# A change to a kernel

A Trainium2 kernel in Tile for eight cores. Each change is traced through the code before it is run; then its result is given, and at the end why.

## The inputs

From the reference program:

~~~python
D_MODEL = 2048
BATCH = 1
SEQ = 1024
DEPTH = 1
HEAD_DIM = 64
N_HEADS_DIL = 12
DIL_PATTERNS = ((128, 1), (512, 4), (2048, 16))
DIL_BLOCK = 128
N_HEADS_GLA = 4
GLA_DK = 128
GLA_DV = 256
GLA_GATE_RANK = 16
GLA_TAU = 16.0
GLA_CHUNK = 64
N_HEADS_MEM = 4
MEM_LEN = 256
REL_BUCKETS = 32
REL_MAX_DIST = 2048
EPS = 1e-6
NEG_INF = -1e30
D_DIL = N_HEADS_DIL * HEAD_DIM
D_GLA_K = N_HEADS_GLA * GLA_DK
D_GLA_V = N_HEADS_GLA * GLA_DV
D_MEM = N_HEADS_MEM * HEAD_DIM
D_MIX = D_DIL + D_GLA_V + D_MEM
IN_SIZES = (D_DIL, D_DIL, D_DIL,
            D_GLA_K, D_GLA_K, D_GLA_V,
            GLA_GATE_RANK,
            D_MEM,
            D_MIX)
D_IN_PROJ = sum(IN_SIZES)
IN_SPLIT_IDX = tuple(int(i) for i in np.cumsum(IN_SIZES)[:-1])
kernel_name = "hybrid_dilated_gla_memory_block"
_drawn_inputs = setup_float32
def setup_float32(seed: int = 0) -> dict:
    key = jax.random.key(0)
    ks = jax.random.split(key, 12)
    nrm = lambda k, shape, s: jax.random.normal(k, shape, jnp.float32) * s
    return {
        "x": nrm(ks[0], (BATCH, SEQ, D_MODEL), 1.0),
        "mem": nrm(ks[1], (BATCH, MEM_LEN, D_MODEL), 1.0),
        "norm_pre_w": 1.0 + nrm(ks[2], (DEPTH, D_MODEL), 0.02),
        "w_in": nrm(ks[3], (DEPTH, D_MODEL, D_IN_PROJ), D_MODEL ** -0.5),
        "rel_bias": nrm(ks[4], (REL_BUCKETS, N_HEADS_DIL), 0.1),
        "w_gla_gate2": nrm(ks[5], (DEPTH, GLA_GATE_RANK, D_GLA_K), GLA_GATE_RANK ** -0.5),
        "b_gla_gate": nrm(ks[6], (DEPTH, D_GLA_K), 0.1),
        "gla_norm_w": 1.0 + nrm(ks[7], (DEPTH, GLA_DV), 0.02),
        "mem_norm_w": 1.0 + nrm(ks[8], (DEPTH, D_MODEL), 0.02),
        "w_mem_kv": nrm(ks[9], (DEPTH, D_MODEL, 2 * D_MEM), D_MODEL ** -0.5),
        "w_out": nrm(ks[10], (DEPTH, D_MIX, D_MODEL), D_MIX ** -0.5),
        "norm_post_w": 1.0 + nrm(ks[11], (DEPTH, D_MODEL), 0.02),
    }
def setup_float32(seed=0):
    import zlib
    import numpy as np
    out = dict(_drawn_inputs(seed))
    spreads = {}
    factors = {'rel_bias': 6.885, 'gla_norm_w': 4.005, 'mem_norm_w': 8.0, 'norm_post_w': 4.111}
    for name, (base, spread) in spreads.items():
        noise = np.random.default_rng([zlib.crc32(name.encode()), seed]).standard_normal(out[name].shape)
        drawn = base * np.exp(spread * noise) if base else spread * noise
        out[name] = __import__('jax').numpy.asarray(drawn.astype(out[name].dtype))
    for name, factor in factors.items():
        out[name] = (out[name] * factor).astype(out[name].dtype)
    return out
def setup_inputs():
    return {k: jnp.asarray(v).astype(jnp.bfloat16) for k, v in setup_float32(0).items()}
~~~

## The kernel

This version passes the check below. Parts that the changes do not touch are left out, as marked.

~~~python
import math
import ml_dtypes
import numpy as np
from concourse import bass, mybir
from concourse.libnrt import (
    TRN2_NUM_CORES_PER_NODE,
    PhysicalAddress,
    get_dma_mask_from_physical,
    logical_to_physical_core_id,
)
from concourse.kernels.custom_comms.operand import DstId, remote_transfer
BF16 = mybir.dt.bfloat16
# ... lines 13 to 15 left out
AX = mybir.AxisListType
# ... lines 17 to 19 left out
NH = 3
# ... lines 21 to 55 left out
        logical_to_physical_core_id(lg, node, trn_type="TRN2")
        for lg in range(TRN2_NUM_CORES_PER_NODE)
    ]
def transfer(arm, rank, mask, sem, src, dst):
    lg = arm.logical - arm.logical % 8 + rank
    base = arm.pa.phys - arm.pa.phys % TRN2_NUM_CORES_PER_NODE
# ... lines 62 to 73 left out
def legal_mask(arm, rank):
    lg = arm.logical - arm.logical % 8 + rank
# ... lines 76 to 87 left out
def kernel(tc, ins, outs):
    nc = tc.nc
    out = outs[0]
    V, S, T, G = nc.vector, nc.scalar, nc.tensor, nc.gpsimd
# ... lines 92 to 94 left out
    d, da = nc.sync.dma_start, nc.scalar.dma_start
    ds = bass.ds
    ident_d = nc.inline_tensor(np.eye(128, dtype=ml_dtypes.bfloat16), name="ident_c")
# ... lines 98 to 111 left out
    with (
        tc.sbuf_pool(name="sb", bufs=1) as sb,
        tc.psum_pool(name="acc", bufs=3) as accp,
        tc.psum_pool(name="tmp", bufs=5) as tmpp,
    ):
        def acc(name, shape=(128, 512), dt=F32):
            return accp.tile(list(shape), dt, name=name, tag="acc")
# ... lines 119 to 135 stand in the diff
        Wq = sb.tile([128, 16, 320], BF16, name="Wq", tag="A", bufs=2)
        Wv = sb.tile([128, 16, 512], BF16, name="Wv", tag="w16")
        Wqk = sb.tile([128, 16, 256], BF16, name="Wqk", tag="Wqk")
        Wg = sb.tile([128, 16, 576], BF16, name="Wg")
        Wm = sb.tile([128, 16, 128], BF16, name="Wm", tag="row", bufs=4)
        xr = [sb.tile([128, 2048], BF16, name=f"xr{t}", tag="row", bufs=4) for t in range(4)]
        def load_v(k0):
            ks = slice(k0, k0 + 8)
            d(out=Wv[:, ks, 0:256], in_=W[:, ks, ds(3328 + 256 * p, 256)])
            d(out=Wv[:, ks, 256:512], in_=W[:, ks, ds(1536 + 192 * p, 256)])
# ... lines 146 to 155 stand in the diff
            d(out=Wk[:, ks, 64:320], in_=W[:, ks, ds(768 + 192 * p, 256)])
            d(out=Wk[:, ks, 0:64], in_=W[:, ks, 4352:4416])
        for k0 in (0, 8):
            ks = slice(k0, k0 + 8)
            d(out=Wq[:, ks, 0:64], in_=W[:, ks, ds(4368 + 64 * p, 64)])
            d(out=Wq[:, ks, 64:320], in_=W[:, ks, ds(192 * p, 256)])
        eps = sb.tile([128, 1], F32, name="eps")
        V.memset(eps[:], EPS)
        onesm = sb.tile([128, 512], BF16, name="onesm")
        G.memset(onesm[:], 1.0)
        reset = sb.tile([128, 512], BF16, name="reset")
        G.memset(reset[:], 1.0)
        G.memset(reset[:, 0:512:64], 0.0)
        vrow = sb.tile([128, 4, 384], BF16, name="vrow")
        vph = sb.tile([128, 4, 384], BF16, name="vph")
        G.memset(vrow[:], 1.0)
        G.memset(vph[:], 1.0)
# ... lines 173 to 206 stand in the diff
        cmask = cst[:, 512:640].unsqueeze(1).to_broadcast([128, 4, 128])
        rt = sb.tile([128, 2], F32, name="rt")
        d(out=rt[:], in_=rt_d[ds(pid, 1), :, :].rearrange("o q c -> (o q) c"))
        g2w = sb.tile([16, 128], BF16, name="g2w")
        da(out=g2w[:], in_=ins["w_gla_gate2"][0])
        mr = []
        for t in range(2):
            mt_ = sb.tile([128, 2048], BF16, name=f"mr{t}", tag="row", bufs=4)
            d(out=mt_[:], in_=mem[0, 128 * t : 128 * t + 128, :])
# ... lines 216 to 223 stand in the diff
            ja = sb.tile([128, 1024], BF16, name=f"ja_{tag}", tag="PT", bufs=2)
            jv = sb.tile([128, 1024], BF16, name=f"jv_{tag}", tag="PT", bufs=2)
            S.activation(out=ja[:], in_=row[:, 0:1024], func=AF.Square, accum_out=ss[:, 0:1])
            V.tensor_tensor_reduce(
                out=jv[:], in0=row[:, 1024:2048], in1=row[:, 1024:2048], scale=1.0, scalar=0.0,
                op0=ALU.mult, op1=ALU.add, accum_out=ss[:, 1:2],
            )
            rstd = sb.tile([128, 2], F32, name=f"rstd_{tag}")
# ... lines 232 to 241 stand in the diff
                for i in range(8):
                    k = 8 * g + i
                    T.transpose(pt[:, i, :], xr[t][:, 128 * k : 128 * k + 128], ident[:])
                if g == 0:
                    V.tensor_tensor(
                        out=xT[:, 0:8, ts_], in0=pt[:], in1=nwb[:, 0:8].unsqueeze(2).to_broadcast([128, 8, 128]), op=ALU.mult
                    )
                else:
                    for i in range(8):
                        S.activation(out=xT[:, 8 + i, ts_], in_=pt[:, i, :], func=AF.Copy, scale=nvec[:, 8 + i : 9 + i])
        gv = sb.tile([128, 4, 256], BF16, name="gv")
        kglr = sb.tile([128, 512], BF16, name="kglr")
        k12 = sb.tile([128, 512], BF16, name="k12")
        qz = [sb.tile([128, 512], BF16, name=f"qz{h}") for h in range(4)]
        qb = [sb.tile([128, 512], BF16, name=f"qb{h}") for h in range(3)]
# ... lines 257 to 262 left out
        krz = sb.tile([128, 2, 4, 128], BF16, name="krz")
        G.memset(krz[64:128, 0], 0.0)
        G.memset(krz[0:64, 1], 0.0)
        rk12 = sb.tile([128, 512], BF16, name="rk12")
        rk0 = sb.tile([128, 512], BF16, name="rk0")
# ... lines 268 to 270 left out
        def mm(o, l, r, k):
            T.matmul(o, l, r, start=(k == 0), stop=(k == 15))
        def full(W_, c0, name):
            ps = acc(name)
# ... lines 275 to 280 stand in the diff
                V.tensor_scalar(
                    out=qb[h][HP[h], :].rearrange("q (b c j) -> q b j c", b=4, c=4),
                    in0=ps[HP[h], :].rearrange("q (b j c) -> q b j c", b=4, c=4),
                    scalar1=0.125, scalar2=None, op0=ALU.mult,
                )
# ... lines 286 to 322 stand in the diff
            J = sb.tile([128, 8], F32, name=f"J{h}", tag="J", bufs=3)
            for c in range(4):
                cs = slice(32 * c, 32 * c + 32)
                V.tensor_tensor(out=J[cs, 0:4], in0=Mn[cs, 0:4], in1=mp[cs, :, 4 + c], op=ALU.min)
                V.tensor_tensor(out=J[cs, 4:8], in0=Mn[cs, 4:8], in1=mp[cs, :, c], op=ALU.min)
            P = sb.tile([128, 8, 256], BF16, name=f"P{h}", tag="P", bufs=2)
# ... lines 329 to 344 stand in the diff
        sg = [sb.tile([128, 512], BF16, name=f"sg{i}") for i in range(4)]
        def finish_head(ob, olo, mi, name):
            rd_ = sb.tile([128, 512], F32, name=f"rd_{name}", tag="rden", bufs=2)
# ... lines 348 to 356 stand in the diff
                i = u % 4
                if u < 4:
                    od = ob[:, 128 * i : 128 * i + 128].rearrange("q (j c) -> q c j", c=4)
                    vs = (rvl[:, hv] if i == 0 else vrow[:, i - 1, hv], vrow[:, i, hv])
                else:
                    od = ob[:, i:512:4]
                    vs = (rvph[:, i, hv], vph[:, i, hv])
                for s_ in range(2):
                    T.matmul(
                        od, vs[s_], PT[:, u, s_, :],
                        start=(u == 1 and s_ == 0), stop=(u == 7 and s_ == 1),
# ... lines 368 to 382 stand in the diff
            shared_outs=[rk12[:], rk0[:], rvph[:], rvl[:], rst[:]],
            sems=3,
            alternate_barrier_sems=True,
        )
        cc = e1.__enter__()
        def pair_send(sem, items):
            for arm in tc.SwitchCoreId([POOL], n=128):
# ... lines 390 to 493 stand in the diff
            else:
# ... lines 495 to 527 stand in the diff
            held(out=wo[:, 4 * j, :], in_=w_out[0, ds(192 * pj + 64, 128), cols])
            held(out=wo[0:64, 4 * j + 1, :], in_=w_out[0, ds(1792 + 64 * pj, 64), cols])
            held(out=wo[64:128, 4 * j + 1, :], in_=w_out[0, ds(192 * pj, 64), cols])
# ... lines 531 to 537 stand in the diff
            T.matmul(ap_[:, sl], kt[:, sl], qt[:, sl], start=True, stop=True, skip_group_check=True)
        at = sb.tile([128, 512], BF16, name="at")
        V.tensor_tensor(
# ... lines 541 to 546 stand in the diff
        sq = [sb.tile([128, 512], BF16, name=f"sq{i}", tag="th", bufs=2) for i in range(2)]
        for i in range(2):
            dv = slice(128 * i, 128 * i + 128)
            for t in range(4):
                sl = slice(128 * t, 128 * t + 128)
                T.matmul(go[i][:, sl], gv[:, t, dv], at[:, sl], start=(t == 0), stop=False, skip_group_check=True)
            for n in range(1, 8):
                sl = slice(64 * n, 64 * n + 64)
# ... lines 555 to 581 stand in the diff
        fin3 = [sb.tile([128, 2048], BF16, name=f"fin3{r}", tag="row", bufs=4) for r in range(2)]
        f0, f1 = (sb.tile([128, 2, 2048], BF16, name=f"fin{t}", tag="A", bufs=2) for t in range(2))
        f2 = sb.tile([128, 2, 2048], BF16, name="fin2", tag="Wqk")
# ... lines 585 to 592 left out
        def quad_send(sem, src, dst, acquire):
            for arm in tc.SwitchCoreId([POOL], n=512):
                me = arm.logical % 8
                peers = {j: 2 * ((me // 2) ^ j) + me % 2 for j in (1, 2, 3)}
                masks = spread(arm, peers.values())
                cc.remote_dma_fused([
                    transfer(arm, k, masks[k], cc.sems[sem], src, dst(j)) for j, k in peers.items()
# ... lines 600 to 616 stand in the diff
        yr = sb.tile([128, 4], F32, name="yr")
        yw = {}
        def yk(t, j, i, first=False, last=False):
            src = (md if i < 2 else mg)[:, i % 2, :] if j == 0 else (rd if i < 2 else rg)[:, j - 1, i % 2, :]
            T.matmul(ys[t][:], src[:, 128 * t : 128 * t + 128], wo[:, 4 * j + i, :], start=first, stop=last)
        def norm_send(t):
            tr = sb.tile([128, 1], F32, name=f"tr{t}", tag="nm", bufs=4)
# ... lines 624 to 642 left out
            jk = sb.tile([128, 512], BF16, name=f"jk{t}", tag="th", bufs=2)
# ... lines 644 to 660 left out
        part(0, DA, last=True)
        finish_rows(0)
        part(1, DA, last=True)
        finish_rows(1)
        part(2, MB)
        part(2, DA, last=True)
        finish_rows(2)
        ys.append(acc("y3"))
        part(3, GL, first=True)
        part(3, MB)
# ... lines 671 to 676 stand in the diff
                for r in range(2):
                    for c in range(2):
                        r0 = 512 * r + 128 * t + 64 * c
                        d(out=out[0, r0 : r0 + 64, :], in_=fin[r][t][64 * c : 64 * c + 64, :])
~~~

## The check

Each version is built for the chip and then run in the instruction-level simulator with its race detector on. The run must end, and the outputs must be finite and agree with the reference within bounds. A version can fail by a data race, a semaphore race, a deadlock, NaN or inf, wrong values, a read of memory that it has not written, or a refusal by the build. The simulator fills memory that was never written with NaN and refuses most reads of bytes that still belong to an earlier tile. Tile gives a tile its slot at its first write; tiles of one tag take their slots in the order in which the code first writes them, while other ready work may be reordered; a deadlock over slots is found when the kernel is built.

## Change 1, to the kernel above

~~~diff
--- before.py
+++ after.py
@@ -119,17 +119,18 @@
         def tmp(shape, dt, name):
             return tmpp.tile(shape, dt, name=name, tag="tmp")
         S.preload_act_table_set("natural_log_exp_and_others")
+        gd = nc.gpsimd.dma_start
+        vecs = sb.tile([35, 128], BF16, name="vecs")
+        gd(out=vecs[0:16, :], in_=ins["norm_pre_w"][0].rearrange("(k p) -> k p", p=128))
+        gd(out=vecs[16:32, :], in_=ins["mem_norm_w"][0].rearrange("(k p) -> k p", p=128))
+        gd(out=vecs[32:34, :], in_=ins["gla_norm_w"][0].rearrange("(k p) -> k p", p=128))
+        gd(out=vecs[34:35, :], in_=ins["b_gla_gate"][:, :])
+        ident = sb.tile([128, 128], BF16, name="ident")
+        da(out=ident[:], in_=ident_d[:, :])
         rb = sb.tile([32, 3], BF16, name="rb")
         da(out=rb[:], in_=ins["rel_bias"][:, :])
         tab = sb.tile([35, 768], BF16, name="tab", tag="rden", bufs=2)
         da(out=tab[:], in_=tab_d[:, :])
-        ident = sb.tile([128, 128], BF16, name="ident")
-        da(out=ident[:], in_=ident_d[:, :])
-        vecs = sb.tile([35, 128], BF16, name="vecs")
-        da(out=vecs[0:16, :], in_=ins["norm_pre_w"][0].rearrange("(k p) -> k p", p=128))
-        da(out=vecs[16:32, :], in_=ins["mem_norm_w"][0].rearrange("(k p) -> k p", p=128))
-        da(out=vecs[32:34, :], in_=ins["gla_norm_w"][0].rearrange("(k p) -> k p", p=128))
-        da(out=vecs[34:35, :], in_=ins["b_gla_gate"][:, :])
         W = w_in[0].rearrange("(k q) c -> q k c", q=128)
         WM = w_mem[0].rearrange("(k q) c -> q k c", q=128)
         Wk = sb.tile([128, 16, 320], BF16, name="Wk", tag="A", bufs=2)
@@ -146,10 +147,10 @@
         def load_x(t):
             d(out=xr[t][:], in_=x[0, 128 * t : 128 * t + 128, :])
         load_x(0)
+        load_x(1)
         load_v(0)
-        load_x(1)
+        load_x(2)
         load_v(8)
-        load_x(2)
         load_x(3)
         for k0 in (0, 8):
             ks = slice(k0, k0 + 8)
@@ -173,34 +174,36 @@
         mvx = sb.tile([128, 2, 128], BF16, name="mvx")
         G.memset(mvx[:], 1.0)
         nvec = sb.tile([128, 35], F32, name="nvec")
-        vp = tmp([128, 35], BF16, "vp")
-        T.transpose(vp[:], vecs[:], ident[0:35, 0:35])
-        V.tensor_copy(out=nvec[:], in_=vp[:])
+        nwb = sb.tile([128, 16], BF16, name="nwb")
         bg = nvec[:, 34:35]
-        nwb = sb.tile([128, 16], BF16, name="nwb")
-        V.tensor_copy(out=nwb[:], in_=nvec[:, 0:16])
+        def columns():
+            vp = tmp([128, 35], BF16, "vp")
+            T.transpose(vp[:], vecs[:], ident[0:35, 0:35])
+            V.tensor_copy(out=nvec[:], in_=vp[:])
+            V.tensor_copy(out=nwb[:], in_=nvec[:, 0:16])
         rbx = sb.tile([35, 3, 32], BF16, name="rbx")
-        V.memset(rbx[:], 1.0)
-        V.tensor_copy(out=rbx[0:32, :, :], in_=rb[:].unsqueeze(2).to_broadcast([32, 3, 32]))
+        G.memset(rbx[:], 1.0)
         bsrc = sb.tile([32, 2, 3, 384], F32, name="bsrc", tag="st")
-        for pt_ in range(2):
-            for h in range(NH):
-                bp = tmp([32, 384], F32, f"bp{pt_}{h}")
-                T.matmul(bp[:], rbx[:, h, :], tab[:, 384 * pt_ : 384 * pt_ + 384], start=True, stop=True)
-                if h == 1:
-                    S.copy(out=bsrc[:, pt_, h, :], in_=bp[:])
-                else:
-                    V.tensor_copy(out=bsrc[:, pt_, h, :], in_=bp[:])
-        pitch = 6 * 384
-        bd = nc.dram_tensor("bias_scratch", [32, pitch], F32, kind="Internal")
-        d(out=bd[:, :], in_=bsrc[:].rearrange("q a b c -> q (a b c)"))
-        base = bd[:, :]
         bias1 = sb.tile([128, 3, 256], F32, name="bias1")
         bias23 = sb.tile([128, 3, 256], F32, name="bias23")
-        for c in range(4):
-            pr = slice(32 * c, 32 * c + 32)
-            d(out=bias1[pr, :, :], in_=bass.AP(base.tensor, 127 - c, [[pitch - 4, 32], [384, 3], [1, 256]]))
-            d(out=bias23[pr, :, :], in_=bass.AP(base.tensor, 3 * 384 + 127 - 32 * c, [[pitch - 1, 32], [384, 3], [1, 256]]))
+        def bias_tiles():
+            V.tensor_copy(out=rbx[0:32, :, :], in_=rb[:].unsqueeze(2).to_broadcast([32, 3, 32]))
+            for pt_ in range(2):
+                for h in range(NH):
+                    bp = tmp([32, 384], F32, f"bp{pt_}{h}")
+                    T.matmul(bp[:], rbx[:, h, :], tab[:, 384 * pt_ : 384 * pt_ + 384], start=True, stop=True)
+                    if h == 1:
+                        S.copy(out=bsrc[:, pt_, h, :], in_=bp[:])
+                    else:
+                        V.tensor_copy(out=bsrc[:, pt_, h, :], in_=bp[:])
+            pitch = 6 * 384
+            bd = nc.dram_tensor("bias_scratch", [32, pitch], F32, kind="Internal")
+            d(out=bd[:, :], in_=bsrc[:].rearrange("q a b c -> q (a b c)"))
+            base = bd[:, :]
+            for c in range(4):
+                pr = slice(32 * c, 32 * c + 32)
+                d(out=bias1[pr, :, :], in_=bass.AP(base.tensor, 127 - c, [[pitch - 4, 32], [384, 3], [1, 256]]))
+                d(out=bias23[pr, :, :], in_=bass.AP(base.tensor, 3 * 384 + 127 - 32 * c, [[pitch - 1, 32], [384, 3], [1, 256]]))
         cst = sb.tile([128, 640], BF16, name="cst")
         d(out=cst[:], in_=cst_d[:, :])
         selt = cst[:, 0:512].rearrange("q (s c) -> q s c", s=4)
@@ -216,8 +219,6 @@
             mr.append(mt_)
         d(out=Wm[:, :, 0:64], in_=WM[:, :, ds(64 * p, 64)])
         d(out=Wm[:, :, 64:128], in_=WM[:, :, ds(256 + 64 * p, 64)])
-        d(out=Wqk[:, :, 0:128], in_=W[:, :, ds(2816 + 128 * p, 128)])
-        d(out=Wqk[:, :, 128:256], in_=W[:, :, ds(2304 + 128 * p, 128)])
         gnw = nvec[:, 32:34]
         def rms_rows(row, tag):
             ss = sb.tile([128, 2], F32, name=f"ss_{tag}")
@@ -232,10 +233,12 @@
             V.tensor_scalar(out=rstd[:, 0:1], in0=ss[:, 1:2], scalar1=1.0 / 2048, scalar2=EPS, op0=ALU.mult, op1=ALU.add)
             S.activation(out=rstd[:, 1:2], in_=ss[:, 0:1], func=AF.Ln, scale=1.0 / 2048, bias=rstd[:, 0:1])
             S.activation(out=rstd[:, 1:2], in_=rstd[:, 1:2], func=AF.Exp, scale=-0.5)
-            V.tensor_scalar(out=row[:], in0=row[:], scalar1=rstd[:, 1:2], scalar2=None, op0=ALU.mult)
+            for c0 in (0, 1024):
+                V.tensor_scalar(
+                    out=row[:, c0 : c0 + 1024], in0=row[:, c0 : c0 + 1024], scalar1=rstd[:, 1:2], scalar2=None, op0=ALU.mult
+                )
         xT = sb.tile([128, 16, 512], BF16, name="xT")
         def xtile(t):
-            rms_rows(xr[t], f"x{t}")
             ts_ = slice(128 * t, 128 * t + 128)
             for g in range(2):
                 pt = tmp([128, 8, 128], BF16, f"xtp{t}{g}")
@@ -275,6 +278,33 @@
             for k in range(16):
                 mm(ps[:], W_[:, k, c0 : c0 + 128], xT[:, k, :], k)
             return ps
+        jobs, due, made = [], [], set()
+        def job(W_, c0, name, done):
+            ps = []
+            def step(k):
+                if k == 0:
+                    ps.append(acc(name))
+                mm(ps[0][:], W_[:, k, c0 : c0 + 128], xT[:, k, :], k)
+                if k == 15:
+                    done(ps[0])
+            jobs.extend((step, k) for k in range(16))
+        def later(n, fn):
+            due.append([n, fn])
+        def tick():
+            for e in due:
+                e[0] -= 1
+            for e in [e for e in due if e[0] <= 0]:
+                due.remove(e)
+                e[1]()
+        def fill(n):
+            for _ in range(n):
+                if jobs:
+                    step, k = jobs.pop(0)
+                    step(k)
+                tick()
+        def until(i):
+            while i not in made:
+                fill(1)
         def qevac(ps, h):
             S.activation(out=qz[h][HP[h], :], in_=ps[HP[h], :], func=AF.Copy, scale=0.125)
             if h < 3:
@@ -286,37 +316,43 @@
         def ph(ap, c):
             return ap[:, c:512:4]
         heads, lg = {}, {}
-        def qk(h):
-            kh, rkh = (kglr, rk0) if h == 0 else (k12, rk12)
+        def qk_begin(h):
             L = sb.tile([128, 8, 256], F32, name=f"L{h}", tag="A", bufs=2)
             M = sb.tile([128, 8], F32, name=f"M{h}", tag="M", bufs=3)
-            for pair in ((1, 2), (3, 0), (4, 5), (6, 7)):
-                lpp = tmp([128, 2, 256], F32, f"lp{h}{pair[0]}")
-                for i, u in enumerate(pair):
-                    lp = lpp[:, i, :]
-                    if u < 4:
-                        lw = qb[h][:, 128 * u : 128 * u + 128]
-                        if u == 0:
-                            T.matmul(lp[:, 0:128], lw, rkh[:, 384:512], start=True, stop=True, skip_group_check=True)
-                            T.matmul(lp[:, 128:256], lw, kh[:, 0:128], start=True, stop=True, skip_group_check=True)
-                        else:
-                            T.matmul(lp, lw, kh[:, 128 * u - 128 : 128 * u + 128], start=True, stop=True, skip_group_check=True)
+            lg[h] = L, M
+        def qk(h, pi):
+            kh, rkh = (kglr, rk0) if h == 0 else (k12, rk12)
+            if pi == 0:
+                qk_begin(h)
+            L, M = lg[h]
+            pair = ((1, 2), (3, 0), (4, 5), (6, 7))[pi]
+            lpp = tmp([128, 2, 256], F32, f"lp{h}{pair[0]}")
+            for i, u in enumerate(pair):
+                lp = lpp[:, i, :]
+                if u < 4:
+                    lw = qb[h][:, 128 * u : 128 * u + 128]
+                    if u == 0:
+                        T.matmul(lp[:, 0:128], lw, rkh[:, 384:512], start=True, stop=True, skip_group_check=True)
+                        T.matmul(lp[:, 128:256], lw, kh[:, 0:128], start=True, stop=True, skip_group_check=True)
                     else:
-                        c = u - 4
-                        lw = ph(qz[h], c)
-                        T.matmul(lp[:, 0:128], lw, ph(rkh, c), start=True, stop=True, skip_group_check=True)
-                        T.matmul(lp[:, 128:256], lw, ph(kh, c), start=True, stop=True, skip_group_check=True)
-                for i, u in enumerate(pair):
-                    bt = bias23[:, h, :] if u > 3 else (bias1m if u == 0 else bias1)[:, h, :]
-                    V.tensor_tensor_reduce(
-                        out=L[:, u, :], in0=lpp[:, i, :], in1=bt, scale=1.0, scalar=-3e38,
-                        op0=ALU.add, op1=ALU.max, accum_out=M[:, u : u + 1],
-                    )
-            lg[h] = L, M
+                        T.matmul(lp, lw, kh[:, 128 * u - 128 : 128 * u + 128], start=True, stop=True, skip_group_check=True)
+                else:
+                    c = u - 4
+                    lw = ph(qz[h], c)
+                    T.matmul(lp[:, 0:128], lw, ph(rkh, c), start=True, stop=True, skip_group_check=True)
+                    T.matmul(lp[:, 128:256], lw, ph(kh, c), start=True, stop=True, skip_group_check=True)
+            for i, u in enumerate(pair):
+                bt = bias23[:, h, :] if u > 3 else (bias1m if u == 0 else bias1)[:, h, :]
+                V.tensor_tensor_reduce(
+                    out=L[:, u, :], in0=lpp[:, i, :], in1=bt, scale=1.0, scalar=-3e38,
+                    op0=ALU.add, op1=ALU.max, accum_out=M[:, u : u + 1],
+                )
+        def maxima(h):
+            Mn = sb.tile([128, 8], BF16, name=f"Mn{h}", tag="Mn", bufs=3)
+            V.tensor_scalar(out=Mn[:], in0=lg[h][1][:], scalar1=-1.0, scalar2=None, op0=ALU.mult)
+            lg[h] += (Mn,)
         def soften(h):
-            L, M = lg[h]
-            Mn = sb.tile([128, 8], BF16, name=f"Mn{h}", tag="Mn", bufs=3)
-            V.tensor_scalar(out=Mn[:], in0=M[:], scalar1=-1.0, scalar2=None, op0=ALU.mult)
+            L, _, Mn = lg[h]
             mp = tmp([128, 4, 8], F32, f"mp{h}")
             for b in range(4):
                 T.matmul(mp[:, b, :], selt[:, b, :], Mn[:], start=True, stop=True, skip_group_check=True)
@@ -329,16 +365,16 @@
             for u in range(8):
                 S.activation(out=P[:, u, :], in_=L[:, u, :], func=AF.Exp, bias=J[:, u : u + 1])
             heads[h] = P
-        def weights(h):
+        pts = {}
+        def weights(h, g):
             P = heads[h]
-            PT = sb.tile([128, 8, 2, 128], BF16, name=f"PT{h}", tag="PTh", bufs=2)
-            for g in range(2):
-                pp = tmp([128, 4, 2, 128], BF16, f"pp{h}{g}")
-                for i in range(4):
-                    for s_ in range(2):
-                        T.transpose(pp[:, i, s_, :], P[:, 4 * g + i, 128 * s_ : 128 * s_ + 128], ident[:])
-                V.tensor_copy(out=PT[:, 4 * g : 4 * g + 4], in_=pp[:])
-            heads[h] = PT
+            if g == 0:
+                pts[h] = sb.tile([128, 8, 2, 128], BF16, name=f"PT{h}", tag="PTh", bufs=2)
+            pp = tmp([128, 4, 2, 128], BF16, f"pp{h}{g}")
+            for i in range(4):
+                for s_ in range(2):
+                    T.transpose(pp[:, i, s_, :], P[:, 4 * g + i, 128 * s_ : 128 * s_ + 128], ident[:])
+            V.tensor_copy(out=pts[h][:, 4 * g : 4 * g + 4], in_=pp[:])
         mg = sb.tile([128, 2, 512], BF16, name="mg")
         md = sb.tile([128, 2, 512], BF16, name="md")
         on = [sb.tile([128, 512], BF16, name=f"on{i}") for i in range(2)]
@@ -348,9 +384,9 @@
             ov, dv = slice(olo, olo + 64), slice(64 - olo, 128 - olo)
             S.activation(out=rd_[ov, :], in_=ob[dv, :], func=AF.Ln)
             S.activation(out=rd_[ov, :], in_=rd_[ov, :], func=AF.Exp, scale=-1.0)
-            V.tensor_tensor(out=on[mi][ov, :], in0=ob[ov, :], in1=rd_[ov, :], op=ALU.mult)
+            later(5, lambda: V.tensor_tensor(out=on[mi][ov, :], in0=ob[ov, :], in1=rd_[ov, :], op=ALU.mult))
         def values(h):
-            PT = heads[h]
+            PT = pts[h]
             ob = tmp([128, 512], F32, f"ob{h}")
             hv = slice(128 * h, 128 * h + 128)
             for u in (1, 2, 3, 0, 4, 5, 6, 7):
@@ -368,15 +404,21 @@
                         skip_group_check=True,
                     )
             finish_head(ob, 0 if h == 1 else 64, 0 if h else 1, f"h{h}")
-        def vtile(t):
-            vb = acc(f"v{t}")
-            for k in range(16):
+        vbs = {}
+        def vpart(t, k0, k1):
+            if k0 == 0:
+                vbs[t] = acc(f"v{t}")
+            vb = vbs[t]
+            for k in range(k0, k1):
                 mm(vb[:, 0:448], xT[:, k, 128 * t : 128 * t + 128], Wv[:, k, 0:448], k)
+        def vout(t):
+            vb = vbs[t]
             V.tensor_copy(out=vrow[:, t, 64:192], in_=vb[:, 256:384])
             V.tensor_copy(out=vrow[:, t, 320:384], in_=vb[:, 384:448])
-            S.copy(out=gv[:, t, :], in_=vb[:, 0:256])
+            last = S.copy(out=gv[:, t, :], in_=vb[:, 0:256])
             d(out=vph[32 * t : 32 * t + 32, :, 64:192], in_=vrow[:, t, 64:192])
             d(out=vph[32 * t : 32 * t + 32, :, 320:384], in_=vrow[:, t, 320:384])
+            return last
         states = sb.tile([128, 8, 256], BF16, name="states")
         e1 = tc.collective(
             replica_groups=[list(range(8))],
@@ -390,104 +432,206 @@
                 mate = (arm.logical % 8) ^ 1
                 cc.remote_dma_fused([transfer(arm, mate, m, cc.sems[sem], a, b) for m, a, b in items])
             cc.wait_inc(cc.sems[sem], 16, acquire=[b for _, _, b in items])
-        for t in range(4):
-            xtile(t)
-            vtile(t)
+        ENG = {mybir.EngineType.PE, mybir.EngineType.DVE, mybir.EngineType.Activation, mybir.EngineType.Pool}
+        order = tc.manual_schedule(engines=ENG)
+        order.__enter__()
+        warm = sb.tile([128, 512], BF16, name="warm", tag="th", bufs=2)
+        V.memset(warm[:], 0.5)
+        wp = tmp([128, 512], F32, "wp")
+        for _ in range(12):
+            T.matmul(wp[:], warm[:, 0:128], warm[:], start=True, stop=True)
+        rms_rows(xr[0], "x0")
+        columns()
+        xtile(0)
+        rms_rows(xr[1], "x1")
+        xtile(1)
+        vpart(0, 0, 8)
+        bias_tiles()
+        vpart(1, 0, 8)
+        rms_rows(xr[2], "x2")
+        xtile(2)
+        vpart(2, 0, 8)
+        vpart(0, 8, 16)
+        rms_rows(xr[3], "x3")
+        vout(0)
+        vpart(1, 8, 16)
+        vout(1)
+        xtile(3)
+        vpart(2, 8, 16)
+        vout(2)
+        vpart(3, 0, 16)
+        v_copy = vout(3)
+        rms_rows(mr[0], "m0")
         wo = sb.tile([128, 16, 512], BF16, name="wo", tag="w16")
         memT = [sb.tile([128, 8, 256], BF16, name=f"memT{i}", tag="row", bufs=4) for i in range(2)]
-        for t in range(2):
-            rms_rows(mr[t], f"m{t}")
-        t3 = full(Wk, 0, "t3")
-        S.copy(out=kglr[:], in_=t3[:])
-        t1 = full(Wk, 128, "t1")
-        key_copy = V.tensor_copy(out=k12[:], in_=t1[:])
-        pair_send(0, [(0x00FF, k12[:], rk12[:]), (0xFF00, kglr[:], rk0[:])])
+        def gf(name):
+            return sb.tile([128, 512], F32, name=name, tag="gf", bufs=4)
+        def keys0(ps):
+            S.copy(out=kglr[:], in_=ps[:])
+        def keys12(ps):
+            nonlocal key_copy
+            key_copy = V.tensor_copy(out=k12[:], in_=ps[:])
+            pair_send(0, [(0x00FF, k12[:], rk12[:]), (0xFF00, kglr[:], rk0[:])])
+        key_copy = None
+        kt, qt, qf = (sb.tile([128, 512], BF16, name=n) for n in ("kt", "qt", "qf"))
+        dks = 128 ** -0.5
+        def queries0(ps):
+            qevac(ps, 0)
+            qevac(ps, 3)
+        def queries12(ps):
+            qevac(ps, 1)
+            qevac(ps, 2)
+        def gla_k(ps):
+            V.tensor_tensor(out=kt[:], in0=ps[:], in1=enb[:], op=ALU.mult)
+        def gla_q(ps):
+            V.scalar_tensor_tensor(out=qt[:], in0=ps[:], scalar=dks, in1=eb[:], op0=ALU.mult, op1=ALU.mult)
+            V.scalar_tensor_tensor(out=qf[:], in0=ps[:], scalar=dks, in1=ef[:], op0=ALU.mult, op1=ALU.mult)
+        def gated(i):
+            def done(gp):
+                gm = sb.tile([128, 512], BF16, name=f"gm{i}", tag="gm", bufs=2)
+                V.tensor_scalar(out=gm[:], in0=gp[:], scalar1=-60.0, scalar2=None, op0=ALU.max)
+                th = sb.tile([128, 512], F32, name=f"th{i}", tag="gf", bufs=4)
+                tb = sb.tile([128, 512], BF16, name=f"tb{i}", tag="th", bufs=2)
+                def expn():
+                    S.activation(out=th[:], in_=gm[:], func=AF.Exp, scale=-1.0)
+                def logn():
+                    S.activation(out=th[:], in_=th[:], func=AF.Ln, bias=1.0)
+                    later(2, sig)
+                def sig():
+                    S.activation(out=tb[:], in_=th[:], func=AF.Exp, scale=-1.0)
+                    later(3, prod)
+                def prod():
+                    V.tensor_tensor(out=sg[i][:], in0=tb[:], in1=gm[:], op=ALU.mult)
+                    made.add(i)
+                later(2, expn)
+                later(4, logn)
+            return done
+        job(Wk, 0, "t3", keys0)
+        job(Wk, 128, "t1", keys12)
+        job(Wq, 0, "t2", queries0)
+        job(Wq, 128, "t0", queries12)
+        job(Wqk, 0, "gk", gla_k)
+        job(Wqk, 128, "gq", gla_q)
         pair_send(1, [
             (0x0FFF, vph[:].rearrange("q a b -> q (a b)"), rvph[:].rearrange("q a b -> q (a b)")),
             (0xF000, vrow[:, 3, :], rvl[:]),
         ])
-        def held(**kw):
+        def held(after=None, **kw):
             ld = d(**kw)
             tc.add_manual_dep(
-                ld.ins, key_copy.ins.name,
+                ld.ins, (after or key_copy).ins.name,
                 mybir.DependencyInfo(mybir.DependencyClass.Sync, mybir.DependencyReason.DATA),
                 reason="keys first",
             )
+        held(v_copy, out=Wqk[:, :, 0:128], in_=W[:, :, ds(2816 + 128 * p, 128)])
+        held(v_copy, out=Wqk[:, :, 128:256], in_=W[:, :, ds(2304 + 128 * p, 128)])
+        def mem_rows(k4):
+            pt = tmp([128, 4, 256], BF16, f"mtp{k4}")
+            for i in range(4):
+                k = 4 * k4 + i
+                for t in range(2):
+                    T.transpose(pt[:, i, 128 * t : 128 * t + 128], mr[t][:, 128 * k : 128 * k + 128], ident[:])
+            for i in range(4):
+                k = 4 * k4 + i
+                if i % 2:
+                    V.tensor_scalar(out=memT[k // 8][:, k % 8, :], in0=pt[:, i, :], scalar1=nvec[:, 16 + k : 17 + k], scalar2=None, op0=ALU.mult)
+                else:
+                    S.activation(out=memT[k // 8][:, k % 8, :], in_=pt[:, i, :], func=AF.Copy, scale=nvec[:, 16 + k : 17 + k])
+        fill(16)
+        rms_rows(mr[1], "m1")
+        fill(3)
+        zp = tmp([128, 512], F32, "zp")
+        T.matmul(zp[:], g2w[:], kglr[0:16, :], start=True, stop=True)
+        az, la = gf("az"), gf("la")
+        S.activation(out=az[:], in_=zp[:], func=AF.Abs, bias=bg)
+        V.tensor_scalar(out=la[:], in0=zp[:], scalar1=bg, scalar2=0.0, op0=ALU.add, op1=ALU.min)
+        fill(3)
+        S.activation(out=az[:], in_=az[:], func=AF.Exp, scale=-1.0)
+        S.activation(out=az[:], in_=az[:], func=AF.Ln, bias=1.0)
+        mem_rows(0)
+        fill(3)
+        V.tensor_tensor(out=la[:], in0=la[:], in1=az[:], op=ALU.subtract)
+        cb, cf = gf("cb"), gf("cf")
+        mem_rows(1)
+        V.tensor_tensor_scan(out=cb[:], data0=reset[:], data1=la[:], initial=0.0, op0=ALU.mult, op1=ALU.add)
+        fill(4)
+        mem_rows(2)
+        fill(3)
         held(out=Wg[:, :, 320:576], in_=W[:, :, ds(5392 + 256 * p, 256)])
         held(out=Wg[:, :, 64:320], in_=W[:, :, ds(4624 + 192 * p, 256)])
         held(out=Wg[:, :, 0:64], in_=W[:, :, ds(6416 + 64 * p, 64)])
         wpost = sb.tile([128, 512], BF16, name="wpost")
         held(out=wpost[:], in_=ins["norm_post_w"][0:1, ds(512 * p, 512)].to_broadcast([128, 512]))
+        V.tensor_tensor_scan(out=cf[:], data0=onesm[:], data1=la[:], initial=0.0, op0=ALU.mult, op1=ALU.add)
+        eb, enb, ef = (sb.tile([128, 512], BF16, name=n) for n in ("eb", "enb", "ef"))
+        dec = sb.tile([128, 8], F32, name="dec")
+        fill(2)
+        mem_rows(3)
+        S.activation(out=enb[:], in_=cb[:], func=AF.Exp, scale=-1.0 / 16)
+        S.activation(out=eb[:], in_=cb[:], func=AF.Exp, scale=1.0 / 16)
+        S.activation(out=dec[:], in_=cb[:, 63:512:64], func=AF.Exp, scale=1.0 / 16)
+        fill(4)
+        S.activation(out=ef[:], in_=cf[:], func=AF.Exp, scale=1.0 / 16)
         bias1m = sb.tile([128, 3, 256], F32, name="bias1m")
         G.tensor_copy(out=bias1m[:, :, 128:256], in_=bias1[:, :, 128:256])
         V.tensor_scalar(out=bias1m[:, :, 0:128], in0=bias1[:, :, 0:128], scalar1=rt[:, 1:2], scalar2=None, op0=ALU.add)
         V.tensor_scalar(out=bias23[:, :, 0:128], in0=bias23[:, :, 0:128], scalar1=rt[:, 1:2], scalar2=None, op0=ALU.add)
-        def gf(name):
-            return sb.tile([128, 512], F32, name=name, tag="gf", bufs=4)
-        zp = tmp([128, 512], F32, "zp")
-        T.matmul(zp[:], g2w[:], kglr[0:16, :], start=True, stop=True)
-        for k4 in range(4):
-            pt = tmp([128, 4, 256], BF16, f"mtp{k4}")
-            for i in range(4):
-                k = 4 * k4 + i
-                for t in range(2):
-                    T.transpose(pt[:, i, 128 * t : 128 * t + 128], mr[t][:, 128 * k : 128 * k + 128], ident[:])
-                if i % 2:
-                    V.tensor_scalar(out=memT[k // 8][:, k % 8, :], in0=pt[:, i, :], scalar1=nvec[:, 16 + k : 17 + k], scalar2=None, op0=ALU.mult)
-                else:
-                    S.activation(out=memT[k // 8][:, k % 8, :], in_=pt[:, i, :], func=AF.Copy, scale=nvec[:, 16 + k : 17 + k])
         mkv = tmp([128, 256], F32, "mkv")
         for k in range(16):
             mm(mkv[:], Wm[:, k, :], memT[k // 8][:, k % 8, :], k)
+            if k % 4 == 3:
+                fill(1)
         mkvs = sb.tile([128, 256], BF16, name="mkvs")
         V.tensor_copy(out=mkvs[:], in_=mkv[:])
+        fill(3)
         mvp = tmp([128, 2, 64], BF16, "mvp")
         for t in range(2):
             T.transpose(mvp[:, t, :], mkvs[64:128, 128 * t : 128 * t + 128], ident[64:128, 64:128])
         V.tensor_copy(out=mvx[:, :, 0:64], in_=mvp[:])
-        t2 = full(Wq, 0, "t2")
-        qevac(t2, 0)
-        qevac(t2, 3)
-        az, la = gf("az"), gf("la")
-        S.activation(out=az[:], in_=zp[:], func=AF.Abs, bias=bg)
-        V.tensor_scalar(out=la[:], in0=zp[:], scalar1=bg, scalar2=0.0, op0=ALU.add, op1=ALU.min)
-        S.activation(out=az[:], in_=az[:], func=AF.Exp, scale=-1.0)
-        S.activation(out=az[:], in_=az[:], func=AF.Ln, bias=1.0)
-        V.tensor_tensor(out=la[:], in0=la[:], in1=az[:], op=ALU.subtract)
-        cb, cf = gf("cb"), gf("cf")
-        V.tensor_tensor_scan(out=cb[:], data0=reset[:], data1=la[:], initial=0.0, op0=ALU.mult, op1=ALU.add)
-        V.tensor_tensor_scan(out=cf[:], data0=onesm[:], data1=la[:], initial=0.0, op0=ALU.mult, op1=ALU.add)
-        eb, enb, ef = (sb.tile([128, 512], BF16, name=n) for n in ("eb", "enb", "ef"))
-        dec = sb.tile([128, 8], F32, name="dec")
-        S.activation(out=enb[:], in_=cb[:], func=AF.Exp, scale=-1.0 / 16)
-        S.activation(out=eb[:], in_=cb[:], func=AF.Exp, scale=1.0 / 16)
-        S.activation(out=dec[:], in_=cb[:, 63:512:64], func=AF.Exp, scale=1.0 / 16)
-        S.activation(out=ef[:], in_=cf[:], func=AF.Exp, scale=1.0 / 16)
-        t0 = full(Wq, 128, "t0")
-        qevac(t0, 1)
-        qevac(t0, 2)
-        qk(0)
-        gk = full(Wqk, 0, "gk")
-        kt, qt, qf = (sb.tile([128, 512], BF16, name=n) for n in ("kt", "qt", "qf"))
-        V.tensor_tensor(out=kt[:], in0=gk[:], in1=enb[:], op=ALU.mult)
-        krp = tmp([128, 512], BF16, "krp")
+        fill(48 - 16 - 3 - 3 - 3 - 4 - 3 - 2 - 4 - 4 - 3)
+        fill(4)
+        qk(0, 0)
+        fill(3)
+        qk(0, 1)
+        fill(3)
+        qk(0, 2)
+        fill(3)
+        qk(0, 3)
+        fill(3)
+        maxima(0)
+        fill(3)
+        soften(0)
+        fill(2)
+        qk(1, 0)
+        fill(3)
+        qk(1, 1)
+        fill(3)
+        qk(1, 2)
+        fill(3)
+        qk(1, 3)
+        maxima(1)
+        fill(2)
+        krz_copy = tmp([128, 512], BF16, "krp")
+        weights(0, 0)
+        fill(3)
+        soften(1)
+        weights(0, 1)
         for t in range(4):
-            T.transpose(krp[:, 128 * t : 128 * t + 128], kt[:, 128 * t : 128 * t + 128], ident[:])
-        V.tensor_copy(out=krz[0:64, 0].rearrange("q a b -> q (a b)"), in_=krp[0:64, :])
-        S.copy(out=krz[64:128, 1].rearrange("q a b -> q (a b)"), in_=krp[64:128, :])
-        qk(1)
-        gq = full(Wqk, 128, "gq")
-        dks = 128 ** -0.5
-        V.scalar_tensor_tensor(out=qt[:], in0=gq[:], scalar=dks, in1=eb[:], op0=ALU.mult, op1=ALU.mult)
-        V.scalar_tensor_tensor(out=qf[:], in0=gq[:], scalar=dks, in1=ef[:], op0=ALU.mult, op1=ALU.mult)
-        soften(0)
+            T.transpose(krz_copy[:, 128 * t : 128 * t + 128], kt[:, 128 * t : 128 * t + 128], ident[:])
+        V.tensor_copy(out=krz[0:64, 0].rearrange("q a b -> q (a b)"), in_=krz_copy[0:64, :])
+        V.tensor_copy(out=krz[64:128, 1].rearrange("q a b -> q (a b)"), in_=krz_copy[64:128, :])
+        fill(3)
+        job(Wg, 320, "gp2", gated(2))
+        job(Wg, 448, "gp3", gated(3))
         tcur = None
-        for n in range(8):
+        def state(n):
+            nonlocal tcur, up
             t, hf = divmod(n, 2)
             if hf == 0:
                 up = tmp([128, 2, 256], F32, f"u{n}")
+                for hf_ in range(2):
+                    T.matmul(up[:, hf_, :], krz[:, hf_, t, :], gv[:, t, :], start=True, stop=True, skip_group_check=True)
             u = up[:, hf, :]
-            T.matmul(u, krz[:, hf, t, :], gv[:, t, :], start=True, stop=True, skip_group_check=True)
             tn = sb.tile([128, 256], F32, name=f"tn{n}", tag="tn", bufs=3)
             if n == 0:
                 V.tensor_copy(out=tn[:], in_=u)
@@ -495,33 +639,34 @@
                 V.scalar_tensor_tensor(out=tn[:], in0=tcur[:], scalar=dec[:, n - 1 : n], in1=u, op0=ALU.mult, op1=ALU.add)
             S.activation(out=states[:, n, :], in_=tn[:], func=AF.Copy, scale=dec[:, n : n + 1])
             tcur = tn
+        up = None
+        state(0)
+        fill(1)
+        values(0)
+        state(1)
+        fill(2)
+        state(2)
+        state(3)
+        qk(2, 0)
+        fill(2)
+        state(4)
+        qk(2, 1)
+        fill(2)
+        state(5)
+        fill(2)
+        qk(2, 2)
+        state(6)
+        fill(2)
+        state(7)
         pair_send(2, [(0xFFFF, states[:, 7, :], rst[:])])
         e1.__exit__(None, None, None)
-        weights(0)
-        soften(1)
-        qk(2)
-        values(0)
-        weights(1)
+        qk(2, 3)
+        maxima(2)
+        fill(2)
+        weights(1, 0)
+        fill(2)
+        weights(1, 1)
         soften(2)
-        def gate(i, c0):
-            gp = acc(f"gp{i}")
-            for k in range(16):
-                mm(gp[:], Wg[:, k, c0 : c0 + 128], xT[:, k, :], k)
-            gm = sb.tile([128, 512], BF16, name=f"gm{i}", tag="gm", bufs=2)
-            V.tensor_scalar(out=gm[:], in0=gp[:], scalar1=-60.0, scalar2=None, op0=ALU.max)
-            th = sb.tile([128, 512], F32, name=f"th{i}", tag="gf", bufs=4)
-            tb = sb.tile([128, 512], BF16, name=f"tb{i}", tag="th", bufs=2)
-            S.activation(out=th[:], in_=gm[:], func=AF.Exp, scale=-1.0)
-            S.activation(out=th[:], in_=th[:], func=AF.Ln, bias=1.0)
-            S.activation(out=tb[:], in_=th[:], func=AF.Exp, scale=-1.0)
-            V.tensor_tensor(out=sg[i][:], in0=tb[:], in1=gm[:], op=ALU.mult)
-        P = sb.tile([128, 4, 256], BF16, name="Pm", tag="P", bufs=2)
-        for t in range(4):
-            lp = tmp([128, 256], F32, f"lm{t}")
-            T.matmul(lp[:], qz[3][:, 128 * t : 128 * t + 128], mkvs[:], start=True, stop=True)
-            nm = sb.tile([128, 1], F32, name=f"nm{t}", tag="nm", bufs=4)
-            V.tensor_reduce(out=nm[:], in_=lp[:], axis=AX.X, op=ALU.max, negate=True)
-            S.activation(out=P[:, t, :], in_=lp[:], func=AF.Exp, bias=nm[:])
         for j in range(4):
             pj = (p, 3 - (p + 2) % 4, (p + 2) % 4, 3 - p)[j]
             cols = ds(512 * p, 512)
@@ -531,7 +676,17 @@
             held(out=wo[:, 4 * j + 2 : 4 * j + 4, :], in_=w_out[0, ds(768 + 256 * pj, 256), cols].rearrange("(i q) c -> q i c", q=128))
         xres = sb.tile([128, 4, 512], BF16, name="xres", tag="row", bufs=4)
         held(out=xres[:], in_=x[0].rearrange("(t q) c -> q t c", q=128)[:, :, ds(512 * p, 512)])
+        fill(3)
         values(1)
+        P = sb.tile([128, 4, 256], BF16, name="Pm", tag="P", bufs=2)
+        for t in range(4):
+            lp = tmp([128, 256], F32, f"lm{t}")
+            T.matmul(lp[:], qz[3][:, 128 * t : 128 * t + 128], mkvs[:], start=True, stop=True)
+            nm = sb.tile([128, 1], F32, name=f"nm{t}", tag="nm", bufs=4)
+            V.tensor_reduce(out=nm[:], in_=lp[:], axis=AX.X, op=ALU.max, negate=True)
+            S.activation(out=P[:, t, :], in_=lp[:], func=AF.Exp, bias=nm[:])
+            fill(1)
+        job(Wg, 0, "gp1", gated(1))
         ap_ = tmp([128, 512], F32, "ap")
         for t in range(4):
             sl = slice(128 * t, 128 * t + 128)
@@ -541,6 +696,25 @@
             out=at[:].rearrange("q (t c) -> q t c", t=4), in0=ap_[:].rearrange("q (t c) -> q t c", t=4),
             in1=cmask, op=ALU.mult,
         )
+        fill(3)
+        weights(2, 0)
+        fill(3)
+        weights(2, 1)
+        fill(3)
+        values(2)
+        fill(2)
+        pp = tmp([128, 4, 2, 128], BF16, "ppm")
+        for t in range(4):
+            for s_ in range(2):
+                T.transpose(pp[:, t, s_, :], P[:, t, 128 * s_ : 128 * s_ + 128], ident[:])
+        PT = sb.tile([128, 4, 2, 128], BF16, name="PTm", tag="PT", bufs=2)
+        V.tensor_copy(out=PT[:], in_=pp[:])
+        fill(4)
+        ob = tmp([128, 512], F32, "obm")
+        for s_ in range(2):
+            T.matmul(ob[:].rearrange("q (a b) -> q a b", b=128), mvx[:, s_, :], PT[:, :, s_, :], start=(s_ == 0), stop=(s_ == 1))
+        finish_head(ob, 0, 1, "m")
+        fill(1)
         rstm = sb.tile([128, 256], BF16, name="rstm", tag="gm", bufs=2)
         V.tensor_scalar(out=rstm[:], in0=rst[:], scalar1=rt[:, 0:1], scalar2=None, op0=ALU.mult)
         go = [tmp([128, 512], F32, f"go{i}") for i in range(2)]
@@ -555,27 +729,18 @@
                 T.matmul(go[i][:, sl], states[:, n - 1, dv], qt[:, sl], start=False, stop=False, skip_group_check=True)
             T.matmul(go[i][:], rstm[:, dv], qf[:], start=False, stop=True, skip_group_check=True)
             S.activation(out=sq[i][:], in_=go[i][:], func=AF.Square)
+        job(Wg, 128, "gp0", gated(0))
+        fill(4)
         ssp = tmp([128, 512], F32, "ssp")
         for i in range(2):
             T.matmul(ssp[:], onesm[:, 0:128], sq[i][:], start=(i == 0), stop=(i == 1))
         grs = gf("grs")
         S.activation(out=grs[:], in_=ssp[:], func=AF.Ln, scale=1.0 / 256, bias=eps[:])
         S.activation(out=grs[:], in_=grs[:], func=AF.Exp, scale=-0.5)
+        fill(5)
         gn = [sb.tile([128, 512], BF16, name=f"gn{i}", tag=("eb", "enb")[i]) for i in range(2)]
         for i in range(2):
             V.scalar_tensor_tensor(out=gn[i][:], in0=go[i][:], scalar=gnw[:, i : i + 1], in1=grs[:], op0=ALU.mult, op1=ALU.mult)
-        weights(2)
-        values(2)
-        pp = tmp([128, 4, 2, 128], BF16, "ppm")
-        for t in range(4):
-            for s_ in range(2):
-                T.transpose(pp[:, t, s_, :], P[:, t, 128 * s_ : 128 * s_ + 128], ident[:])
-        PT = sb.tile([128, 4, 2, 128], BF16, name="PTm", tag="PT", bufs=2)
-        V.tensor_copy(out=PT[:], in_=pp[:])
-        ob = tmp([128, 512], F32, "obm")
-        for s_ in range(2):
-            T.matmul(ob[:].rearrange("q (a b) -> q a b", b=128), mvx[:, s_, :], PT[:, :, s_, :], start=(s_ == 0), stop=(s_ == 1))
-        finish_head(ob, 0, 1, "m")
         rr = sb.tile([128, 2, 3, 2, 512], BF16, name="rr", tag="st")
         rd, rg = rr[:, 0], rr[:, 1]
         ssr = sb.tile([128, 4, 3], F32, name="ssr")
@@ -600,17 +765,20 @@
                 ])
             cc.wait_inc(cc.sems[sem], 16, acquire=acquire)
         fl = lambda ap: ap.rearrange("q a b -> q (a b)")
-        gate(2, 320)
-        gate(3, 448)
+        until(3)
         for i in range(2):
             V.tensor_tensor(out=mg[:, i, :], in0=gn[i][:], in1=sg[2 + i][:], op=ALU.mult)
         quad_send(1, fl(mg[:]), lambda j: fl(rg[:, j - 1]), [rg])
-        gate(1, 0)
-        V.tensor_tensor(out=md[:, 1, :], in0=on[1][:], in1=sg[1][:], op=ALU.mult)
-        quad_send(0, md[:, 1, :], lambda j: rd[:, j - 1, 1, :], [rd[:, :, 1, :]])
-        gate(0, 128)
-        V.tensor_tensor(out=md[:, 0, :], in0=on[0][:], in1=sg[0][:], op=ALU.mult)
-        quad_send(2, md[:, 0, :], lambda j: rd[:, j - 1, 0, :], [rd[:, :, 0, :]])
+        def send_b():
+            V.tensor_tensor(out=md[:, 1, :], in0=on[1][:], in1=sg[1][:], op=ALU.mult)
+            quad_send(0, md[:, 1, :], lambda j: rd[:, j - 1, 1, :], [rd[:, :, 1, :]])
+        def send_a():
+            V.tensor_tensor(out=md[:, 0, :], in0=on[0][:], in1=sg[0][:], op=ALU.mult)
+            quad_send(2, md[:, 0, :], lambda j: rd[:, j - 1, 0, :], [rd[:, :, 0, :]])
+        until(1)
+        send_b()
+        until(0)
+        send_a()
         ys = [acc(f"y{t}") for t in range(3)]
         yss = sb.tile([128, 4], F32, name="yss")
         yb = sb.tile([128, 4], F32, name="yb")
@@ -671,6 +839,7 @@
         part(3, DA, last=True)
         finish_rows(3)
         norm_send(3)
+        order.__exit__(None, None, None)
         e2.__exit__(None, None, None)
         for t in range(4):
             with tc.If(pid == 0):
~~~

### Trace

1. The diff, in order.
- `vecs` loads move to the GpSimd DMA queue; `ident` loads earlier.
- `load_x`/`load_v` calls are reordered (tags row, w16).
- `columns()` and `bias_tiles()` wrap old code; the `rbx` memset moves to Pool.
- The two Wqk loads become `held(v_copy, ...)`.
- `rms_rows` scales in two halves and leaves `xtile`.
- A queue `jobs/due/made` with `fill`, `later`, `until` spreads the projections.
- `qk`, `maxima`, `soften`, `weights`, `vpart`/`vout`, `state` are split up; `finish_head` defers its product.
- `tc.manual_schedule(engines=ENG)` brackets the body; a `warm`/`wp` warm-up is added (tags th, tmp).
- `pair_send(1)` is now traced before `pair_send(0)`; a `krz` copy moves from ScalarE to VectorE; the gates become jobs.

2. Early loads. Does every byte of `vecs` and `rbx` have a writer? Rows 0:16, 16:32, 32:34, 34:35 cover 35 rows, without cast, legal on GpSimd. `rbx` gets ones everywhere, then rows 0:32 from `rb`, then the matmul. `columns()` is called before `xtile(0)`, the first reader of `nwb` and `nvec`; `bg` and `gnw` are only views. `rms_rows` is called for x0 to x3, each before its `xtile(t)`. Closed.

3. Job numbering. 16 steps each: t3 1-16, t1 17-32, t2 33-48, t0 49-64, gk 65-80, gq 81-96, gp2 97-112, gp3 113-128, gp1 129-144, gp0 145-160. Fills: 16, 19, 22, 25, 29, 32 (after `mem_rows(2)`), 34, 38, four in mkv 42, 45, then 48-45=3 gives 48, then 52 before `qk(0, 0)`.

4. Is `key_copy` still None at the first default `held`? `keys12` runs in step k=15 of t1, fill 32, just before `held(out=Wg...)`. `nonlocal key_copy` has its binding in `kernel`. `held(v_copy, ...)` uses the returned `S.copy`. Closed by the count 32.

5. Names before use. `zp` reads kglr after fill 19; t3 ended at 16. `qk(0, 0)` at 52 needs qb[0] from t2 at 48. `qk(1, 0)` at 69 needs t0 at 64. `gla_k` at 80 reads `enb`, written before 38; the kt transposes come after 80. `gla_q` at 96 reads eb and ef, written by 38; the first reader of qt, `ap_`, is after 108. `bias1m` is written before `qk(0, 1)`. `lg[h]` has two members until `maxima` adds `Mn`, after part 3 and before `soften`.

6. Do the deferred calls all come out? gp2 ends at 112: the same fill ticks, so expn is at 113, logn 115, sig 117, prod 120. gp3: 129, 131, 133, 136. gp1 is made at 152, gp0 at 168; `until` keeps ticking with empty jobs. Head products: h0 at 92, h1 at 109, h2 at 122, m at 128, all before `send_b`/`send_a`. Closed.

7. Slots with small tags. P: P2 after both `weights(0, ·)`, Pm after both `weights(1, ·)`. All close in code order.

8. tmp peaks at three of five, as at obm, go0, go1 and at go0, go1, ssp. acc: v0, v1, v2 are open together; v3 comes after `vout(0)`. Jobs hold one; y0 to y2 come after them, and y3 last. Interleaved accumulations sit in separate tiles, hence separate banks; the Trainium skill's PSUM page makes a `first_mm` clear only the bank it writes. `up` gets two starts in one bank, but neither half accumulates further. Closed.

9. Tag row is the tight place. Four slots: xr0-3, then mr0 (xr0), mr1 (xr1), Wm (xr2), memT0 (xr3), then memT1. memT1 is first written in `mem_rows(2)` on ScalarE, while mr0 and mr1 are still read in `mem_rows(3)` and Wm later in mkv. Five live tiles, four slots: a deadlock under the fixed order? The release of mr0 needs only the PE transposes of `mem_rows(3)`. Between them PE has t1 k=13..15 (bank already held), t2 k=0,1 (an acc slot freed by the t3 copy at fill 16 or by `vout(3)`), and a tmp bank for pt3, with pt0 and pt1 drained into memT0 earlier. None waits on the stalled ScalarE or VectorE entries. `key_copy` stalls behind memT1 on VectorE, but nothing that PE issues up to `mem_rows(3)` depends on it. If the order is kept per engine, as the `engines=ENG` set indicates, PE runs ahead and the stall ends. The inside of `manual_schedule` is not printed; an order across engines would turn this into a cycle.

10. Pool order. `pair_send(1)` waits for the mate's rows, then `pair_send(0)`, then the `bias1m` copy. Every core traces the same order, each send precedes its own wait, and the semaphores are separate. `quad_send` 1, 0, 2 likewise. Reads of rk0, rk12, rvph, rvl and rst follow acquiring waits. No cycle, no shared counter.

11. Remaining. The `krz` copy moved to VectorE has a PSUM input and SBUF output on the same partitions 64:128: legal. `wp` is written and never read, harmless. Wqk lands before gk at 65; f2 reuses it after 96. `gn` takes the eb/enb slots after 96. `norm_send` and the e2 entry are left out and not judged.

12. Weighing. No unwritten read, double-met semaphore or illegal operand emerged. The riskiest new access is the memT1 first write; it is closed by the `mem_rows(3)` transposes, which depend on nothing behind it. The forecast is a pass, with a slot deadlock as the remaining risk.

Verdict before the run: it passes the check (chance of passing: 73 in 100).

### Result

The version passed the check.

## Why change 1 passed

A near version read memory that it had not written, or went out of bounds:

~~~text
concourse.bass_interp.WorkerFailure: Worker process crashed during simulation: 1 (exit code 1), 2 (exit code 1), 5 (exit code 1), 6 (exit code 1)
Worker 1 raised RuntimeError: Attempt to read data for sbuf tensor sg3_208 (id: 61) accessed memory that's uninitialized
(The other workers' errors are in this exception's `raised`, and on stderr.)
~~~

From that version to this one:

~~~diff
--- before.py
+++ after.py
@@ -279,5 +279,5 @@
                 mm(ps[:], W_[:, k, c0 : c0 + 128], xT[:, k, :], k)
             return ps
-        jobs, due = [], []
+        jobs, due, made = [], [], set()
         def job(W_, c0, name, done):
             ps = []
@@ -303,4 +303,7 @@
                     step(k)
                 tick()
+        def until(i):
+            while i not in made:
+                fill(1)
         def qevac(ps, h):
             S.activation(out=qz[h][HP[h], :], in_=ps[HP[h], :], func=AF.Copy, scale=0.125)
@@ -484,5 +487,5 @@
             V.scalar_tensor_tensor(out=qt[:], in0=ps[:], scalar=dks, in1=eb[:], op0=ALU.mult, op1=ALU.mult)
             V.scalar_tensor_tensor(out=qf[:], in0=ps[:], scalar=dks, in1=ef[:], op0=ALU.mult, op1=ALU.mult)
-        def gated(i, then=None):
+        def gated(i):
             def done(gp):
                 gm = sb.tile([128, 512], BF16, name=f"gm{i}", tag="gm", bufs=2)
@@ -500,6 +503,5 @@
                 def prod():
                     V.tensor_tensor(out=sg[i][:], in0=tb[:], in1=gm[:], op=ALU.mult)
-                    if then:
-                        then()
+                    made.add(i)
                 later(2, expn)
                 later(4, logn)
@@ -764,4 +766,5 @@
             cc.wait_inc(cc.sems[sem], 16, acquire=acquire)
         fl = lambda ap: ap.rearrange("q a b -> q (a b)")
+        until(3)
         for i in range(2):
             V.tensor_tensor(out=mg[:, i, :], in0=gn[i][:], in1=sg[2 + i][:], op=ALU.mult)
@@ -773,8 +776,7 @@
             V.tensor_tensor(out=md[:, 0, :], in0=on[0][:], in1=sg[0][:], op=ALU.mult)
             quad_send(2, md[:, 0, :], lambda j: rd[:, j - 1, 0, :], [rd[:, :, 0, :]])
-        fill(len(jobs))
-        while due:
-            tick()
+        until(1)
         send_b()
+        until(0)
         send_a()
         ys = [acc(f"y{t}") for t in range(3)]
~~~

The tightest place is the product feeding the first quad send: `in0=gn[i][:], in1=sg[2 + i][:]`. `sg[3]` is written only when the deferred `prod` of gp3 is emitted.

gp3's sixteenth matmul falls in fill 128. Its chain then comes out at fills 129 (`expn`), 131 (`logn`), 133 (`sig`) and 136 (`prod`). The printed fills before the quad send end at 133, after the `fill(5)` behind `grs`. `until(3)` supplies the missing three. It keeps calling `fill(1)` until `made.add(i)` has run, so the write is emitted before the read. `sg[2]` was made at 120. `until(1)` and `until(0)` do the same for gp1 (152) and gp0 (168).

The near version had no `until(3)`. It emitted the `mg` products at fill 133, and `fill(len(jobs))` and `while due: tick()` came only after them. At 133, `sg[2]` was written and `sg[3]` was not, which matches `sg3_208` "uninitialized". Its later drain still covered `send_b` and `send_a`.

The deciding rule comes from the code: a deferred closure emits its instruction only when a tick reaches zero, so a reader traced earlier has no writer to depend on. The message confirms it.

On a chip. No chip run of this version is shown, and a pass in the simulator leaves that open.

The trace in hindsight. The forecast was right. Step 6 decided it: 136 for gp3's product, with `until` ticking on to it (at fills 134 to 136 the queue still holds gp1's steps; the jobs are empty only in `until(0)`'s last eight fills). It did not set 136 against the 133 fills reached at the quad send, and the last step named memT1 as the riskiest access instead.

Step 10 is false at "`pair_send(1)` waits for the mate's rows": `cc.wait_inc` by default executes nothing and holds no engine. This core's later accesses to the buffers in `acquire=` wait for the count, and here Pool goes on.

Step 9 rested on the unprinted inside of `manual_schedule`. The pass settles that the memT1 first write makes no deadlock in the build or the simulator. `norm_send` and the entry of `e2` are left out.

To carry over. When instructions are emitted by queued closures on a countdown, count the ticks up to each reader and compare with the tick that emits its writer. A drain placed after the reader does not help it.
